# A change to a kernel

A Trainium2 kernel in raw Bass. Each change is traced through the code before it is run; then its result is given, and at the end why.

## The inputs

From the reference program:

~~~python
D_MODEL = 1024
BATCH = 1
SEQ = 256
DEPTH = 2
HEAD_DIM = 64
ROPE_THETA = 10000.0
A_Q_HEADS = 8
A_KV_HEADS = 2
A_WINDOW = 128
A_BLOCK = 128
B_Q_HEADS = 8
B_Q_RANK = 256
B_IDX_HEADS = 8
B_IDX_DIM = HEAD_DIM
B_TOPK_MAX = 256
B_QBLOCK = 128
C_HEADS = 16
C_BLOCK = 256
C_TOPK = 3
C_QCHUNK = 16
D_FF = 4 * D_MODEL
N_EVEN = (DEPTH + 1) // 2
N_ODD = DEPTH // 2
DN_ALPHA = (2 * DEPTH) ** 0.25
DN_BETA = (8 * DEPTH) ** -0.25
LN_EPS = 1e-5
RMS_EPS = 1e-6
AB_WIDTHS = (A_Q_HEADS * HEAD_DIM, A_KV_HEADS * HEAD_DIM, A_KV_HEADS * HEAD_DIM,
             B_Q_RANK, HEAD_DIM, HEAD_DIM, B_IDX_DIM, B_IDX_HEADS)
AB_IN_WIDTH = sum(AB_WIDTHS)
AB_MIX_WIDTH = (A_Q_HEADS + B_Q_HEADS) * HEAD_DIM
C_WIDTH = C_HEADS * HEAD_DIM
N_A_LAYERS = DEPTH // 2
N_B_LAYERS = DEPTH - N_A_LAYERS
HGRN_EXPAND = 128
HGRN_HEADS = D_MODEL // HGRN_EXPAND
HGRN_DK = HGRN_EXPAND
HGRN_DV = D_MODEL // HGRN_HEADS
HGRN_CHUNK = 64
MLA_HEADS = 16
MLA_NOPE = 128
MLA_ROPE = 64
MLA_V = 128
def setup_inputs(seed=0):
    out = dict(first_inputs(seed))
    for name, value in second_inputs(seed + 1).items():
        if name != "x":
            out[name + "_2"] = value
    return out
def setup_inputs(seed=0):
    import zlib
    import numpy as np
    out = dict(_drawn_inputs(seed))
    spreads = {}
    factors = {'ab_q_norm': 8.0,
     'ab_sinks': 6.295,
     'hgrn_norm_2': 3.351,
     'hgrn_g_norm_2': 4.693,
     'mla_norm_2': 8.0,
     'mla_q_norm_2': 8.0,
     'kv_in_norm_2': 8.0,
     'kv_norm_2': 8.0,
     'final_norm_2': 8.807,
     'mlp_norm_2': 4.258}
    for name, (base, spread) in spreads.items():
        noise = np.random.default_rng([zlib.crc32(name.encode()), seed]).standard_normal(out[name].shape)
        drawn = base * np.exp(spread * noise) if base else spread * noise
        out[name] = __import__('jax').numpy.asarray(drawn.astype(out[name].dtype))
    for name, factor in factors.items():
        out[name] = (out[name] * factor).astype(out[name].dtype)
    return out
~~~

## The kernel

This version passes the check below. Parts that the changes do not touch are left out, as marked.

~~~python
import math
import concourse.bass as bass
from concourse import mybir
from contextlib import ExitStack
D = 1024
SEQ = 256
P = 128
TT = SEQ // P
KT = D // P
HD = 64
D_FF = 4 * D
HEADS_A, KV_A, HEADS_B, HEADS_C = 8, 2, 8, 16
# ... lines 13 to 17 left out
ALPHA = (2 * 2) ** 0.25
# ... lines 19 to 22 left out
SLOTS = 4
AB = 0
M0 = AB + 11
CU = M0 + 32
M1 = CU + 16
# ... lines 28 to 31 left out
UNITS = M3 + 32
PAIRS = D_FF // 256
# ... lines 34 to 50 left out
        step = 2.0 ** (math.floor(math.log2(abs(x))) - bits + 1)
# ... lines 52 to 62 left out
def two_block_kernel(nc, stream, ada_w, ada_b, x, x_t, pos, cols, ln_g, ln_b, sinks, g_norm, final_norm,
# ... lines 64 to 69 left out
    with ctx:
# ... lines 71 to 74 left out
        raw = sb("raw", [P, SLOTS, UNIT])
        w_hi = sb("w_hi", [P, SLOTS, UNIT], f32r)
        w_lo = sb("w_lo", [P, SLOTS, UNIT], f32r)
        X = sb("X", [P, TT, D])
        hT = sb("hT", [P, 2, KT, SEQ], f32r)
        hT_hi, hT_lo = hT[:, 0], hT[:, 1]
        R = sb("R", [P, 2, KT, SEQ], f32r)
# ... lines 82 to 84 left out
        ones = sb("ones", [P, P])
# ... lines 86 to 99 left out
        bn = sb("bn", [P, TT, 2, 6])
        mv = sb("mv", [P, TT, 2])
# ... lines 102 to 104 left out
        nmr = sb("nmr", [P, TT])
        rstd = sb("rstd", [P, 16])
# ... lines 107 to 109 left out
        B = [banks[:, i, :] for i in range(8)]
# ... lines 111 to 123 left out
        ada_acc, gate_r = arena(ADAC, 3 * D), arena(GATE, D)
# ... lines 125 to 138 left out
        def adas_before(s_, k=0, part=0):
            return KT * (0, 2, 4, 7)[s_] + SUMS[s_] * k + part
        late_w = [arena(SCR + 5120 + D * i, D) for i in range(2)]
        N = arena(SCR, TT, D)
        rows = arena(SCR + 2048, 2, D)
# ... lines 144 to 158 left out
        H_Q, H_K, H_F, H_V, H_G, H_ST = 0, 2048, 4096, 6144, 8192, 10240
# ... lines 160 to 197 left out
        (ld_const, ld_row, ld_gate, ld_level, ld_bias, ld_sink, ld_vec, ld_pos, ld_x, ld_gn, ld_rope2, ld_fn) = map(sem, (
            "ld_const", "ld_row", "ld_gate", "ld_level", "ld_bias", "ld_sink", "ld_vec", "ld_pos", "ld_x", "ld_gn", "ld_rope2",
            "ld_fn"))
# ... lines 201 to 233 left out
        O_TILES = {"hg": [tile_at(H_F, j) for j in range(8)],
                   "la": [tile_at(L_QN, j) for j in range(8)], "lb": [tile_at(L_QN, 8 + j) for j in range(8)]}
        STAGE = {"hg": (HTF, HTF + 512), "la": (TURNED, TURNED), "lb": (HTF, HTF + 512)}
# ... lines 237 to 242 left out
        def whole(s_, k):
            return [("ada", s_, k, part) for part in range(SUMS[s_])]
        def turn_pair(name, j):
# ... lines 246 to 256 stand in the diff
            s = rest(1) + rest(2) + fills(AB, "N", "h", "plain", [two(cq)]) + [("norm2", cq, AB)]
            s += fills(AB + 1, "N", "h", "plain", [two(A[:, AB_TOK:AB_TOK + 512])]) + rest(3) + [("angles",)]
# ... lines 259 to 270 left out
            for i in range(8 + DUO_LAG):
# ... lines 272 to 276 left out
                if 1 <= i <= KT:
                    s += [("ada_row", i - 1)]
# ... lines 279 to 285 stand in the diff
                taken, parts[:] = parts[:n_], parts[n_:]
                return taken
# ... lines 288 to 299 left out
            for j in range(8):
                u, c = CU + 4 + j, j - 3
                s += score(c) if c >= 0 else []
                s += collect(c - 1) if c >= 1 else []
                s += (exps(c) if c >= 0 else []) + fills(u, "T", "h", "rope", [C_TMP]) + rest(u - 1 + SLOTS)
# ... lines 305 to 317 stand in the diff
            for j in range(4):
                s += fills(HG + 2 + j, "T", "h", "silu", [A[:, H_Q + 512 * j:H_Q + 512 * (j + 1)]]) + rest(HG + 6 + j)
# ... lines 320 to 323 left out
            between = [value(HG + 10 + j, 2 + j) for j in range(2)]
# ... lines 325 to 368 left out
        mod = (sc_c, bi_c)
        LATE = (4, 6)
        RAW = (4, 5, 6)
# ... lines 372 to 382 stand in the diff
        STEPS += bound(6, "rms", ML + 17, own("mlp", 8)) + [("final_row",), ("mlp", 3, M3, None, None)]
        STEPS += bound(7, "final", M3 + 31, None)
# ... lines 385 to 388 left out
        def T_unit(u0, k):
            return u0 + (2 * k - 1 if k else 0)
# ... lines 391 to 454 left out
        def _(pe):
# ... lines 456 to 460 left out
            def claim(b):
                if b in held:
                    pe.wait_ge(*held[b])
# ... lines 464 to 529 left out
            def lead(units):
                for t in range(TT):
                    for i, u in enumerate(units):
# ... lines 533 to 539 left out
                        for k in range(KT):
                            if i == 0 and k % 4 == 0:
                                pe.wait_ge(pair_ready, n["pair"] - 1 + k // 4)
                            at = P * t
                            last = mm3(B[b][:, 256 * t:256 * t + 256], hT_hi[:, k, at:at + P], hT_lo[:, k, at:at + P],
# ... lines 545 to 548 left out
            def down(u, s, lh, ll, first, tiles=range(TT)):
# ... lines 550 to 557 left out
                if TT - 1 in tiles:
                    m.then_inc(unit_done, 1)
# ... lines 560 to 566 stand in the diff
                        wait_second()
                    if between is not None:
# ... lines 569 to 619 left out
            def groups(t):
                n["norm"] += 1
                for j in range(2):
                    if t == 1 and j == 0:
                        n["half"] += 1
                        pe.wait_ge(half_ready, n["half"])
                    else:
                        pe.wait_ge(n_ready, n["norm"])
                    group(2 * t + j, [N[:, t, P * f:P * f + P] for f in range(4 * j, 4 * j + 4)], t == 1 and j == 0)
# ... lines 629 to 664 left out
            def duo_pv(g):
# ... lines 666 to 671 left out
                for t in range(TT):
                    for e in range(2):
                        m = pe.matmul(B[3][64 * e:64 * e + 64, P * t:256], d["v"][e][t],
                                      d["p"][e][:, 0:256] if t == 0 else d["p"][e][:, 256:384], start=t == 0, stop=t == 1,
                                      skip_group_check=True)
# ... lines 677 to 681 left out
            def group_x(b, t, j, by_vector=False):
                pe.wait_ge(y_read, n["y"] + (2 * t + j if n["turned"] == "hg" else 2 * j + t) + 1)
                group(b, [X[:, t, P * f:P * f + P] for f in range(4 * j, 4 * j + 4)], by_vector)
            def among_last(at):
                if at == (1, 0, 1):
                    group_x(2, 0, 0)
# ... lines 688 to 693 stand in the diff
                    group_x(2, 0, 0)
                elif at == (1, 1, 0):
# ... lines 696 to 698 left out
            def qk(k):
                h, bank = head(k), B[4 + k % 2]
# ... lines 701 to 703 left out
                for t in range(TT):
# ... lines 705 to 708 left out
                    m = pe.matmul(bank[:, 256 * t:256 * t + P], ident_b[:, :], causal_b[:, :], start=False, stop=True,
                                  skip_group_check=True)
# ... lines 711 to 728 left out
            def mlp(m, u0, s_gate):
                f0, p0 = n["fill"], n["plain"]
                def up(k, kp, u, s):
# ... lines 732 to 743 left out
                    if not first:
                        for kt in range(KT):
# ... lines 746 to 748 left out
                            for a in range(2):
                                last = pe.matmul(B[2 * kp + a][:, 0:256], wl[:, kt, P * a:P * a + P], hT_hi[:, kt, :],
                                                 start=False, stop=kt == KT - 1, skip_group_check=True)
                        last.then_inc(unit_done, 1)
# ... lines 753 to 759 stand in the diff
                        last = mm3(B[(f0 + kp) % 2][:, 256 * a:256 * a + 256],
                                   wh[:, kt, P * a:P * a + P], wl[:, kt, P * a:P * a + P],
                                   hT_hi[:, kt, :], hT_lo[:, kt, :], kt == 0 and not (late and a), kt == KT - 1)
                    last.then_inc(unit_done, 1)
                def dn(k, kp, u, s, first=False):
                    pe.wait_ge(lo_done, u + 1)
                    pe.wait_ge(u_ready, PAIRS * m + k + 1)
# ... lines 767 to 794 left out
                for b in range(4):
                    held[b] = (gate_read, n["gates"]) if s_gate and b < 2 else (u_sum, PAIRS * (m + 1) - 1 + b // 2)
# ... lines 797 to 803 stand in the diff
                                  stop=False, skip_group_check=True)
                return m
            def slice_rows(b, q0, k, w):
                for q in range(2):
                    at = 32 * (q0 + q)
# ... lines 809 to 811 left out
            def row_columns(s_):
                pe.wait_ge(row_ready, {0: 1, 1: 3}[s_])
                for j in range(4):
                    for q in range(4):
                        r = slice(32 * q, 32 * q + 1)
                        m = pe.matmul(B[q][:, j:j + 1], mod_rows[s_][r, P * j:P * j + P], ones[r, 0:1], start=True, stop=True,
                                      skip_group_check=True)
# ... lines 819 to 824 stand in the diff
                if first:
                    pe.wait_ge(row_ready, 2)
# ... lines 827 to 836 left out
            for step in STEPS:
# ... lines 838 to 840 left out
                elif kind == "finish":
                    if a[0] == 0:
# ... lines 843 to 845 left out
                        for k in range(KT):
                            pe.wait_ge(ld_start[k], 16)
                            for part in range(2):
                                slice_rows(row_bank[0], 2 * part, k, start_w[k][:, D * part:D * part + D]).then_inc(ada_used, 1)
                        row_columns(0)
                    elif a[0] == 1:
                        for q in range(4):
# ... lines 853 to 865 stand in the diff
                        bias_rows(row_bank["gate"], gate_r, 2)
                    for i, k in enumerate(a[1:]):
# ... lines 868 to 990 left out
                elif kind == "bound":
                    b, what, _, _, second, units = a
# ... lines 993 to 995 left out
                    pe.wait_ge(gate_read, n["gates"])
                    if what != "final":
# ... lines 998 to 1004 stand in the diff
                        else:
                            groups(1)
# ... lines 1007 to 1057 left out
        def _(act):
# ... lines 1059 to 1064 left out
            def ahead(u, i=0):
                if isinstance(i, int) and u + SLOTS >= UNITS:
                    return
                v = u + SLOTS
                hi(4 * i + v if not isinstance(i, int) else v, v % SLOTS, i + (v // SLOTS + 1))
            def turned(b, j, scale, bias):
                t = j // 2 % 2
                n["pair"] += 1
                act.wait_ge(pair_turned, n["pair"] - 4)
                for i in range(4):
                    k = 4 * (j % 2) + i
                    ins = act.activation(hTf[:, k, P * t:P * t + P], B[b][:, P * i:P * i + P], ACT.Identity,
                                         scale=scale[:, k:k + 1], bias=bias[:, k:k + 1])
                ins.then_inc(pair_f, 1)
            def normalise(t, rms):
                n["rstd"] += 1
                act.wait_ge(rstd_ready, n["rstd"])
                bias = zero8[:, 0:1] if rms else nmr[:, t:t + 1]
                c = slice(512 * t, D)
                act.activation(N[:, t, c], X[:, t, c], ACT.Identity, scale=rstd[:, t:t + 1], bias=bias).then_inc(n_ready, 1)
# ... lines 1085 to 1123 left out
            def mlp(m, u0, s_ada, s_gate):
                f0 = n["fill"]
                def relu(k, kp, u):
                    act.wait_ge(unit_done, u + 1)
                    if not (isinstance(k, int) and PAIRS * m + k < 2):
                        act.wait_ge(u_ready, k + (PAIRS * m - 1))
# ... lines 1130 to 1133 left out
                relu(0, 0, T_unit(u0, 0))
                ahead(T_unit(u0, 0))
# ... lines 1136 to 1141 stand in the diff
                    act.wait_ge(late_zero, m + 1)
                    act.dma_start(gate_r[0:1, :], ada_b[s_gate:s_gate + 1, 2 * D:3 * D]).then_inc(late_bias, 16)
# ... lines 1144 to 1166 left out
            def load_row(k):
                for part in range(2):
# ... lines 1169 to 1174 stand in the diff
            def gate_rows(b):
                act.wait_ge(gate_ps, n["gates"] + 1)
                act.wait_ge(y_read, 4 * n["gates"]) if n["gates"] else None
# ... lines 1178 to 1186 left out
            for step in STEPS:
# ... lines 1188 to 1335 left out
                elif kind == "turn":
                    name, j = a
                    n["pair"] += 1
                    if j >= 2:
                        act.wait_ge(pair_ready, n["pair"] - 2)
                    elif j == 0:
                        act.wait_ge(pair_ready, n["pair"] - 1)
                        act.wait_ge(roped, n["rope"])
                    act.wait_ge(pair_turned, n["pair"] - 4)
# ... lines 1345 to 1359 stand in the diff
                elif kind == "down":
                    ahead(a[0])
                elif kind == "bound":
                    b, what, last_unit, scales, second, _ = a
                    rms = b >= 4
                    act.wait_ge(pair_ready, n["pair"])
                    def square(t):
                        if what == "lnrms":
                            act.wait_ge(x_ready, TT * n["x"] + t + 1)
                        for h in range(2):
                            if what != "lnrms":
                                act.wait_ge(y_read, 4 * b + 2 * t + h + 1)
                            c = slice(512 * h, 512 * h + 512)
                            ins = act.activation(N[:, t, c], X[:, t, c], ACT.Square, accum_out=ss[:, t, h:h + 1])
                        ins.then_inc(sq_done, 1)
# ... lines 1375 to 1404 left out
                    if what == "lnrms":
# ... lines 1406 to 1412 left out
                        ahead(last_unit - 1)
                        normalise(1, True)
# ... lines 1415 to 1434 stand in the diff
                    mlp(a[0], a[1], a[2], a[3])
                elif kind == "hg_start":
                    act.wait_ge(pair_ready, n["pair"])
                    act.dma_start(A[:, H_E:H_E + LEVELS * P], consts[:, 4 * P:]).then_inc(ld_level, 16)
                    act.dma_start(gn_r, g_norm.partition_broadcast(P)).then_inc(ld_gn, 16)
# ... lines 1440 to 1493 left out
        def _(v):
            n = dict(step=0, plain=0, rope=0, pair=0, e=0, row=0, n=0, gates=0, x=0, y=0, sq=0, root=0, out=0, half=0, f=0, staged=0, u={})
            def link(ins):
                n["step"] += 1
                ins.then_inc(v_step, 1)
                v.wait_ge(v_step, n["step"])
            def mark(ins):
                n["step"] += 1
                ins.then_inc(v_step, 1)
            def root_made():
                n["out"] += 1
                v.wait_ge(root_out, n["out"])
            def variance(t, rms, eps=RMS_EPS):
                if rms:
                    link(v.scalar_tensor_tensor(out=ve[:, t:t + 1], in0=mv[:, t, 0:1], scalar=mv[:, t, 0:1],
# ... lines 1509 to 1522 stand in the diff
                v.wait_ge(pair_f, n["f"])
                link(v.tensor_copy(hi, f))
                v.tensor_tensor(lo, f, hi, ALU.subtract).then_inc(pair_ready, 1)
            def split_tile(t, hi, lo):
                for j in range(2):
                    c = slice(4 * j, 4 * j + 4)
                    split(hTf[:, c, P * t:P * t + P], hi[:, c, P * t:P * t + P], lo[:, c, P * t:P * t + P])
# ... lines 1530 to 1536 left out
            def low(u, s):
                v.wait_ge(hi_done, u + 1)
                v.tensor_tensor(w_lo[:, s, :], raw[:, s, :], w_hi[:, s, :], ALU.subtract).then_inc(lo_done, 1)
            def ada(s, k, part):
# ... lines 1541 to 1543 left out
                    v.wait_ge(ld_bias, 16 * (s + 1))
                else:
                    v.wait_ge(ada_used, adas_before(s, k - 1, part + 1))
# ... lines 1547 to 1553 stand in the diff
                    loads = 16 * (7 * m + 1) if at == 0 else 16 * (m + 1)
                    v.wait_ge(ld_late[at], loads if isinstance(i, int) else 16 * i + (loads + 16))
                    v.wait_ge(late_used, used)
                    v.scalar_tensor_tensor(out=gate_r, in0=late_w[at], scalar=col, in1=gate_r,
                                           op0=ALU.mult, op1=ALU.add).then_inc(late_used, 1)
                def square(k, kp, step, u_free):
                    v.wait_ge(fill_read, k + (p0 + 1))
                    if isinstance(k, int) and k < 2:
                        v.tensor_tensor(u_f[:, kp, :], u_f[:, kp, :], u_f[:, kp, :], ALU.mult).then_inc(u_sum, 1)
                        v.wait_ge(u_sum, k + (PAIRS * m + 1))
                        step -= 1
                    else:
                        v.tensor_tensor(two(u_f[:, kp, :]), banks[:, 2 * kp:2 * kp + 2, 0:256], two(u_f[:, kp, :]),
                                        ALU.add).then_inc(u_sum, 1)
                        v.wait_ge(u_sum, k + (PAIRS * m + 1))
                        v.scalar_tensor_tensor(out=u_f[:, kp, :], in0=u_f[:, kp, :], scalar=0.0, in1=u_f[:, kp, :],
                                               op0=ALU.max, op1=ALU.mult).then_inc(v_step, 1)
                        v.wait_ge(v_step, step + 1)
                    if u_free is not None:
                        v.wait_ge(unit_done, u_free + 1)
                    v.tensor_copy(u_hi[kp], two(u_f[:, kp, :])).then_inc(v_step, 1)
                    v.wait_ge(v_step, step + 2)
                    v.tensor_tensor(u_lo[kp], two(u_f[:, kp, :]), u_hi[kp], ALU.subtract).then_inc(u_ready, 1)
                def low_ahead(u, i=0):
# ... lines 1578 to 1586 stand in the diff
                for u in range(u0, u0 + 3):
                    low_ahead(u)
# ... lines 1589 to 1592 left out
                if m >= 2:
# ... lines 1594 to 1600 left out
                    st = n["step"] - 4
# ... lines 1602 to 1617 left out
                for k in (PAIRS - 2, PAIRS - 1):
                    square(k, k % 2, st, D_unit(u0, k - 2))
                    st += 2
# ... lines 1621 to 1627 stand in the diff
                n["step"], n["plain"] = st, p0 + PAIRS
            def duo_maxima(g):
                b, at = 2 * (g % 2), duo(g)["bank"]
# ... lines 1631 to 1682 left out
            def finish(s):
                v.wait_ge(ada_col, s + 1)
                shift, sc1 = B[3][:, 0:KT], B[3][:, KT:2 * KT]
                by_bank = lambda x_: x_.rearrange("p (b k) -> p b k", b=2) if s < 2 else x_
                if s < 2:
                    shift, sc1 = banks[:, 0:2, 0:4], banks[:, 2:4, 0:4]
                if s == 0:
                    link(v.tensor_scalar(by_bank(sc_c[:, :]), sc1, 1.0, None, ALU.add))
                    v.tensor_copy(by_bank(bi_c[:, :]), shift).then_inc(col_ready, 1)
                else:
                    g = vec[:, COL["ln_g"] + KT * (s - 1):COL["ln_g"] + KT * s]
                    b = vec[:, COL["ln_b"] + KT * (s - 1):COL["ln_b"] + KT * s]
                    link(v.tensor_scalar(by_bank(tmp_c[:, 0, :]), sc1, 1.0, None, ALU.add))
                    link(v.tensor_tensor(sc_c[:, :], tmp_c[:, 0, :], g, ALU.mult))
                    link(v.tensor_tensor(tmp_c[:, 1, :], tmp_c[:, 0, :], b, ALU.mult))
                    v.tensor_tensor(by_bank(bi_c[:, :]), by_bank(tmp_c[:, 1, :]), shift, ALU.add).then_inc(col_ready, 1)
# ... lines 1699 to 1704 stand in the diff
                        for j in range(4):
                            c = slice(2 * j, 2 * j + 2)
# ... lines 1707 to 1820 left out
                elif kind == "index":
# ... lines 1822 to 1827 left out
                    for t in range(TT):
# ... lines 1829 to 1832 left out
                        else:
                            ins = v.scalar_tensor_tensor(out=score[:, c], in0=r, scalar=iw[:, t, h:h + 1],
# ... lines 1835 to 1849 left out
                elif kind == "chosen":
                    link(v.tensor_scalar(chosen_b[:, :], score, TAKEN / 2, NEG, ALU.is_gt, ALU.mult))
                    for t in range(TT):
                        c = slice(256 * t, 256 * t + P)
                        ins = v.tensor_tensor(chosen_b[:, c], chosen_b[:, c], causal_b[:, :], ALU.min)
# ... lines 1855 to 1889 left out
                elif kind == "turn":
                    name, j = a
                    at, c = STAGE[name][j % 2], slice(2 * j, 2 * j + 2)
                    split(two(A[:, at:at + 512]), *(t_[:, c, :] for t_ in TURN_TO[name]))
                elif kind == "bound":
                    b, what, last_unit, _, second, lead = a
                    if b == 0:
# ... lines 1897 to 1912 stand in the diff
                                ins = v.tensor_tensor(X[:, t, c], y[:, :], X[:, t, c], ALU.add)
# ... lines 1914 to 1923 stand in the diff
                        ins = (v.tensor_scalar(N[:, 1, 0:512], X[:, 1, 0:512], rstd[:, 1:2], None, ALU.mult) if rms else
                               v.tensor_scalar(N[:, 1, 0:512], X[:, 1, 0:512], mv[:, 1, 0:1], rstd[:, 1:2],
# ... lines 1926 to 1932 stand in the diff
                        if what == "ln":
                            for k in range(4):
                                ins = v.tensor_scalar(hTf[:, k, q], B[2][:, P * k:P * k + P], a[3][0][:, k:k + 1],
                                                      a[3][1][:, k:k + 1], ALU.mult, ALU.add)
                        else:
                            ins = v.tensor_tensor(hTf[:, c, q], B[bank][:, :].rearrange("p (k s) -> p k s", k=4),
                                                  a[3][0][:, c].unsqueeze(2).to_broadcast([P, 4, P]), ALU.mult)
                        ins.then_inc(staged, 1)
                        n["staged"] += 1
# ... lines 1942 to 1961 stand in the diff
                        link(v.tensor_tensor(ve[:, t:t + 1], ss[:, t, 0:1], ss[:, t, 1:2], ALU.add))
                        v.tensor_scalar(ve[:, t:t + 1], ve[:, t:t + 1], 1.0 / D, RMS_EPS, ALU.mult, ALU.add).then_inc(var_ready, 1)
                        n["root"] += 1
                    def split_part(t, j):
                        c, q = slice(4 * j, 4 * j + 4), slice(P * t, P * t + P)
                        split(hTf[:, c, q], hT_hi[:, c, q], hT_lo[:, c, q])
# ... lines 1968 to 2031 left out
                    if what == "final":
# ... lines 2033 to 2037 left out
                        v.tensor_tensor(N[:, 0, :], N[:, 0, :], rows[:, 0, :], ALU.mult).then_inc(out_ready, 1)
                        residual(1, (1,))
                        row_root(1, True)
                        v.wait_ge(rstd_ready, n["root"])
                        for h in range(2):
                            c = slice(512 * h, 512 * h + 512)
# ... lines 2044 to 2075 stand in the diff
                    mlp(a[0], a[1], a[2], a[3])
                elif kind == "hg_start":
# ... lines 2078 to 2129 left out
                elif kind == "hg_out":
# ... lines 2131 to 2142 left out
                    for i in range(2):
                        rb = rstd[:, 8 * t + 4 * i:8 * t + 4 * i + 4].unsqueeze(2).to_broadcast([P, 4, P])
                        ins = v.tensor_tensor(o[:, 4 * i:4 * i + 4, :], ps[i], rb, ALU.mult)
# ... lines 2146 to 2168 left out
    kt = np.concatenate([ak[:, :64], ak[:, :64], ak[:, 64:], ak[:, 64:], bk, bk, bik, bik], axis=1)
# ... lines 2170 to 2190 left out
    def columns(a):
        return np.asarray(a).reshape(-1, P).T
# ... lines 2193 to 2234 left out
~~~

## The check

Each version is built for the chip and then run in the instruction-level simulator with its race detector on. The run must end, and the outputs must be finite and agree with the reference within bounds. A version can fail by a data race, a semaphore race, a deadlock, NaN or inf, wrong values, a read of memory that it has not written, or a refusal by the build. The simulator fills memory that was never written with NaN and refuses most reads of bytes that still belong to an earlier tile.

## Change 1, to the kernel above

~~~diff
--- before.py
+++ after.py
@@ -246,11 +246,12 @@
             return [("turn", name, j)]
         def rest(u):
             return [("rest", u)]
-        def downs(u0, groups, after=None, tiles=range(TT)):
+        def downs(u0, groups, after=None, tiles=range(TT), held_low=()):
             s, n_ = [], len(groups)
             for j, g in enumerate(groups):
                 if j < n_ - 2:
-                    s += [("down", u0 + j, g, j == 0, tiles)] + (after or {}).get(j, []) + rest(u0 + j + SLOTS)
+                    s += [("down", u0 + j, g, j == 0, tiles)] + (after or {}).get(j, [])
+                    s += [] if j in held_low else rest(u0 + j + SLOTS)
             return s + [("last", u0 + n_ - 2, groups[-2:])]
         def ab_steps():
             cq = A[:, AB_CQ:AB_CQ + 512]
@@ -279,7 +280,7 @@
                 if i == 6:
                     s += rest(AB + 10)
             s += [("rows", 0, 0)]
-            return s + downs(AB + 7, [0, 1, 2, 3], {0: [("row_out", 1)]})
+            return s + downs(AB + 7, [0, 1, 2, 3], {0: [("row_out", 1)], 1: [("finish", 1)]}, held_low=(1,))
         def c_steps():
             parts = [("ada", 3, k, part) for k in range(KT) for part in range(2)]
             def some(n_):
@@ -305,13 +306,13 @@
                 s += (spread(c) if c >= 0 else []) + [("ahead", u)]
                 if j:
                     s += rope(j - 1)
-                s += some(j != 1)
+                s += some(1)
             diag, turned = (lambda c, kind=kind: [(kind, 8 + c)] for kind in ("diag", "turned"))
             half = lambda g: [("half", CU + 12 + g, g)]
             s += score(5) + collect(4) + exps(5) + rope(7) + half(0) + diag(5) + score(6) + exps(6) + turned(5) + half(1)
             s += diag(6) + score(7) + collect(5) + exps(7) + turned(6) + rest(CU + 15) + diag(7) + collect(6) + turned(7)
             s += some(2) + collect(7) + [("rows", 1, 0)]
-            return s + downs(CU + 12, [0, 1, 2, 3], {0: some(1), 1: some(len(parts))}, (1,))
+            return s + downs(CU + 12, [0, 1, 2, 3], {0: some(len(parts))}, (1,), (1,))
         def hg_steps():
             value = lambda u, j: fills(u, "N", "h", "plain", [arena(H_V, TT, D)[:, :, 256 * j:256 * j + 256]])
             s = [("hg_start",)] + value(HG, 0) + rest(HG + 4) + value(HG + 1, 1) + rest(HG + 5)
@@ -372,11 +373,9 @@
         def bound(b, what, last_unit, sb_, second=None, lead=()):
             return [("bound", b, what, last_unit, sb_, second, lead)]
         STEPS = [("start",), ("finish", 0)] + ab_steps()
-        STEPS += [("finish", 1)] + bound(0, "ln", AB + 10, mod) + [
-            ("rows", 0, 1), ("mlp", 0, M0, 2, 1)]
-        STEPS += [("finish", 2)] + bound(1, "ln", M0 + 31, mod, lead=(CU, CU + 1)) + [("gate", 2)] + c_steps()
-        STEPS += [("finish", 3)] + bound(2, "ln", CU + 15, mod) + [
-            ("rows", 1, 1), ("mlp", 1, M1, None, 3)]
+        STEPS += bound(0, "ln", AB + 10, mod) + [("mlp", 0, M0, 2, 1)]
+        STEPS += bound(1, "ln", M0 + 31, mod, lead=(CU, CU + 1)) + [("gate", 2)] + c_steps()
+        STEPS += [("finish", 3)] + bound(2, "ln", CU + 15, mod) + [("mlp", 1, M1, None, 3)]
         STEPS += bound(3, "lnrms", M1 + 31, own("hgrn"), lead=(HG, HG + 1)) + hg_steps()
         STEPS += bound(4, "rms", HG + 19, own("mlp")) + [("mlp", 2, M2, None, None)]
         STEPS += bound(5, "rms", M2 + 31, own("kv_in"), own("mla")) + mla_steps()
@@ -560,7 +559,7 @@
             def down_last(u, rows_, wait_second, between=None):
                 w = [parts_of(u + i, 2) for i in range(2)]
                 order = ([(0, 0, 0), (0, 0, 1), (1, 0, 0), (1, 0, 1), (0, 1, 0), (1, 1, 0), (0, 1, 1), (1, 1, 1)]
-                         if between in (None, among_first)
+                         if between in (None, among_first, among_mod)
                          else [(0, 0, 0), (0, 1, 0), (1, 0, 0), (1, 1, 0), (0, 0, 1), (1, 0, 1), (0, 1, 1), (1, 1, 1)])
                 for i, t, h in order:
                     if (i, t, h) == (1, 0, 0):
@@ -688,6 +687,11 @@
                     group_x(3, 1, 0)
                 elif at == (1, 1, 1):
                     group_x((n["fill"] + 1) % 2, 0, 1)
+            def among_mod(at):
+                if at == (0, 1, 0):
+                    columns(2)
+                elif at == (1, 1, 1):
+                    groups(0)
             def among_first(at):
                 if at == (0, 1, 0):
                     made["raw"] = n["pair"] + 1
@@ -753,7 +757,7 @@
                         return
                     for a, kt in order:
                         if isinstance(k, int) and k == 0 and a == 0 and kt % 4 == 0:
-                            pe.wait_ge(pair_ready, n["pair"] - (0 if kt or m == 2 else 1))
+                            pe.wait_ge(pair_ready, n["pair"] - (0 if kt or m == 2 else 2 if m < 2 else 1))
                         if late and (a, kt) == (1, 0):
                             group_x(2, 1, 1, True)
                             n["y"] += 2 * TT
@@ -797,7 +801,7 @@
                 weights(D_unit(u0, k))
                 pe.wait_ge(u_ready, PAIRS * m + k)
                 down_last(D_unit(u0, k - 1), [(u_hi[j], u_lo[j]) for j in ((k - 1) % 2, k % 2)],
-                          lambda: pe.wait_ge(u_ready, PAIRS * m + k + 1), among_first if m == 2 else None)
+                          lambda: pe.wait_ge(u_ready, PAIRS * m + k + 1), {0: among_mod, 2: among_first}.get(m))
             def bias_rows(b, row, n_):
                 for q in range(n_):
                     m = pe.matmul(B[b][32 * q:32 * q + 32, :], ones[0:1, 0:32], row[0:1, 512 * q:512 * q + 512], start=True,
@@ -819,6 +823,14 @@
                 m.then_inc(ada_col, 1)
                 for q in range(4):
                     held[q] = (col_ready, s_ + 1)
+            def columns(s_):
+                claim(3)
+                pe.wait_ge(ada_used, adas_before(s_, KT))
+                for j in range(2 * KT):
+                    m = pe.matmul(B[3][:, j:j + 1], ada_acc[:, P * j:P * j + P], ones[:, 0:1], start=True, stop=True,
+                                  skip_group_check=True)
+                m.then_inc(ada_col, 1)
+                held[3] = (col_ready, s_ + 1)
             def gate(first=False):
                 if n["y"]:
                     pe.wait_ge(y_read, n["y"] - 2)
@@ -853,13 +865,7 @@
                             claim(q)
                         row_columns(1)
                     else:
-                        claim(3)
-                        pe.wait_ge(ada_used, adas_before(a[0], KT))
-                        for j in range(2 * KT):
-                            m = pe.matmul(B[3][:, j:j + 1], ada_acc[:, P * j:P * j + P], ones[:, 0:1], start=True, stop=True,
-                                          skip_group_check=True)
-                        m.then_inc(ada_col, 1)
-                        held[3] = (col_ready, a[0] + 1)
+                        columns(a[0])
                 elif kind == "gate_sum":
                     if a[0] == 0:
                         pe.wait_ge(ld_gate, 16 * (len(gate_bufs) + 1))
@@ -998,7 +1004,8 @@
                         if what == "lnrms":
                             n["norm"] += 1
                             n["half"] += 1
-                        groups(0)
+                        if b != 1:
+                            groups(0)
                         n["norm"] += what == "lnrms"
                         if units:
                             lead(units)
@@ -1136,6 +1143,8 @@
                 relu(1, 1, T_unit(u0, 1))
                 ahead(T_unit(u0, 1))
                 ahead(D_unit(u0, 0))
+                if m < 2:
+                    load_rows(m, 1)
                 if s_ada:
                     ada_begin(s_ada)
                 if s_gate:
@@ -1169,6 +1178,11 @@
                     if k >= 2:
                         act.wait_ge(ada_used, adas_before(1, k - 2, part + 1))
                     act.dma_start(row_w[k % 2][part], ada_w[1, k, :, D * part:D * part + D]).then_inc(ld_rows[part][k % 2], 16)
+            def load_rows(layer, j):
+                if n["x"]:
+                    act.wait_ge(x_ready, TT * n["x"])
+                act.dma_start(rows[:, 0, :], ln_g[layer, j].partition_broadcast(P)).then_inc(ld_row, 16)
+                act.dma_start(rows[:, 1, :], ln_b[layer, j].partition_broadcast(P)).then_inc(ld_row, 16)
             def row_out(s_):
                 r = slice(0, 64 if s_ == "gate" else P)
                 act.activation(mod_rows[s_][r, :], B[row_bank[s_]][r, :], ACT.Copy).then_inc(row_ready, 1)
@@ -1345,15 +1359,8 @@
                     at = STAGE[name][j % 2]
                     act.activation(A[:, at:at + 512], B[j][:, :], ACT.Copy).then_inc(pair_f, 1)
                 elif kind == "rows":
-                    layer, j = a
-                    if j:
-                        act.wait_ge(pair_turned, n["pair"] - 4)
-                    else:
-                        act.wait_ge(duo_out, 8 * layer + 8)
-                    if n["x"]:
-                        act.wait_ge(x_ready, TT * n["x"])
-                    act.dma_start(rows[:, 0, :], ln_g[layer, j].partition_broadcast(P)).then_inc(ld_row, 16)
-                    act.dma_start(rows[:, 1, :], ln_b[layer, j].partition_broadcast(P)).then_inc(ld_row, 16)
+                    act.wait_ge(duo_out, 8 * a[0] + 8)
+                    load_rows(*a)
                 elif kind == "final_row":
                     act.wait_ge(pair_turned, n["pair"] - 4)
                     act.dma_start(rows[:, 0, :], final_norm.partition_broadcast(P)).then_inc(ld_fn, 16)
@@ -1415,20 +1422,25 @@
                         n["pair"] += 1
                         turned(3, 3, *scales)
                         ahead(last_unit)
-                    for t in range(TT if what != "lnrms" else 0):
-                        if b >= 4 and t == 0:
-                            square(t)
-                        if what != "final" or t == 0:
-                            normalise(t, rms)
-                        if what != "final":
-                            if t == 0 and b < 3:
-                                act.wait_ge(col_ready, b + 2)
-                            if t:
-                                n["pair"] += 1
-                            else:
-                                turned(0, 0, *scales)
-                            turned(2 * t + 1, 2 * t + 1, *scales)
-                            ahead(last_unit - 1 + t)
+                    if what == "final":
+                        square(0)
+                        normalise(0, rms)
+                    if what == "ln":
+                        normalise(0, rms)
+                        act.wait_ge(col_ready, b + 2)
+                        turned(0, 0, *scales)
+                        if b == 2:
+                            normalise(1, rms)
+                        turned(1, 1, *scales)
+                        if b == 1:
+                            ahead(last_unit - 1)
+                        if b != 2:
+                            normalise(1, rms)
+                        n["pair"] += 1
+                        turned(3, 3, *scales)
+                        if b != 1:
+                            ahead(last_unit - 1)
+                        ahead(last_unit)
                     if a[0] < 4:
                         n["x"] += 1
                 elif kind == "mlp":
@@ -1509,14 +1521,29 @@
                                                 in1=mv[:, t, 1:2], op0=ALU.mult, op1=ALU.add))
                     return v.tensor_scalar(ve[:, t:t + 1], ve[:, t:t + 1], eps, None, ALU.add)
                 return v.tensor_scalar(ve[:, t:t + 1], mv[:, t, 1:2], LN_EPS, None, ALU.add)
-            def row_root(t, rms):
+            def row_variance(t, rms):
                 link(v.bn_aggr(mv[:, t, :], bn[:, t, :, :]))
                 variance(t, rms).then_inc(var_ready, 1)
+                n["root"] += 1
+            def row_shift(t):
+                root_made()
+                v.scalar_tensor_tensor(out=nmr[:, t:t + 1], in0=mv[:, t, 0:1], scalar=-1.0,
+                                       in1=rstd[:, t:t + 1], op0=ALU.mult, op1=ALU.mult).then_inc(rstd_ready, 1)
+            def row_root(t, rms):
+                row_variance(t, rms)
                 if not rms:
-                    root_made()
-                    v.scalar_tensor_tensor(out=nmr[:, t:t + 1], in0=mv[:, t, 0:1], scalar=-1.0,
-                                           in1=rstd[:, t:t + 1], op0=ALU.mult, op1=ALU.mult).then_inc(rstd_ready, 1)
-                n["root"] += 1
+                    row_shift(t)
+            def affine(t):
+                if t == 0:
+                    n["row"] += 1
+                    v.wait_ge(ld_row, 32 * n["row"])
+                link(v.tensor_tensor(X[:, t, :], N[:, t, :], rows[:, 0, :], ALU.mult))
+                v.tensor_tensor(X[:, t, :], X[:, t, :], rows[:, 1, :], ALU.add).then_inc(x_ready, 1)
+                n["x"] += 1
+                v.wait_ge(x_ready, n["x"])
+            def normalised():
+                n["n"] += 1
+                v.wait_ge(n_ready, n["n"])
             def split(f, hi, lo):
                 n["pair"] += 1
                 n["f"] += 1
@@ -1547,7 +1574,7 @@
                 v.scalar_tensor_tensor(out=ada_acc[:, c], in0=ada_part(part), scalar=silu_c[:, k:k + 1], in1=ada_acc[:, c],
                                        op0=ALU.mult, op1=ALU.add).then_inc(ada_used, 1)
             def mlp(m, u0, s_ada, s_gate):
-                p0, st = n["plain"], n["step"]
+                p0 = n["plain"]
                 def late(k, used, i=0):
                     at = k if isinstance(i, int) else 0
                     col = silu_c[:, k:k + 1] if isinstance(i, int) else silu_c[:, bass.ds(i + k, 1)]
@@ -1578,9 +1605,13 @@
                     low(4 * i + (u + SLOTS), u % SLOTS)
                 if s_gate:
                     v.memset(gate_r, 0.0).then_inc(late_zero, 1)
-                square(0, 0, st, None)
-                square(1, 1, st + 1, None)
-                st -= 2
+                for k in range(2):
+                    square(k, k, n["step"], None)
+                    n["step"] += 1
+                    if m < 2:
+                        normalised()
+                        affine(k)
+                st = n["step"] - 4
                 if s_ada:
                     zero_acc()
                     v.wait_ge(ld_bias, 16 * (s_ada + 1))
@@ -1621,7 +1652,7 @@
                     if s_ada:
                         for part in range(3):
                             ada(s_ada, KT - PAIRS + k, part)
-                    if T_unit(u0, k) + SLOTS < UNITS:
+                    if T_unit(u0, k) + SLOTS < UNITS and (m or k < PAIRS - 1):
                         low_ahead(T_unit(u0, k))
                     if k < PAIRS - 1 and D_unit(u0, k - 1) + SLOTS < UNITS:
                         low_ahead(D_unit(u0, k - 1))
@@ -1699,6 +1730,8 @@
             for step in STEPS:
                 kind, a = step[0], step[1:]
                 if kind == "finish":
+                    if a[0] == 1:
+                        finish(1)
                     if a[0] == 0:
                         low(0, 0)
                         finish(0)
@@ -1897,16 +1930,32 @@
                         v.wait_ge(ld_x, 16)
                     if b < 4:
                         v.wait_ge(gate_read, b + 1)
+                    def gated(t, h):
+                        if (t, h) == (1, 1):
+                            v.wait_ge(unit_done, last_unit + 1)
+                        else:
+                            v.wait_ge(y_done, 3 * b + 2 * t + h + 1)
+                        c = slice(512 * h, 512 * h + 512)
+                        v.tensor_tensor(N[:, t, c], B[4 + 2 * t + h][:, :], gate_r[:, c], ALU.mult).then_inc(y_read, 1)
+                        n["y"] += 1
+                    def added(t, h):
+                        c = slice(512 * h, 512 * h + 512)
+                        v.wait_ge(y_read, n["y"])
+                        link(v.scalar_tensor_tensor(out=X[:, t, c], in0=X[:, t, c], scalar=ALPHA, in1=N[:, t, c],
+                                                    op0=ALU.mult, op1=ALU.add))
+                        (link if h else mark)(v.bn_stats(bn[:, t, h, :], X[:, t, c]))
                     def residual(t, halves=(0, 1)):
                         for h in halves:
+                            if b < 4:
+                                gated(t, h)
+                                added(t, h)
+                                continue
                             if (t, h) == (1, 1):
                                 v.wait_ge(unit_done, last_unit + 1)
                             else:
                                 v.wait_ge(y_done, 3 * b + (t + 2 * h if b == 6 else 2 * t + h) + 1)
                             y, c = B[4 + 2 * t + h], slice(512 * h, 512 * h + 512)
-                            if b < 4:
-                                ins = v.tensor_tensor(N[:, t, c], y[:, :], gate_r[:, c], ALU.mult)
-                            elif b - 1 in LATE:
+                            if b - 1 in LATE:
                                 ins = v.scalar_tensor_tensor(out=X[:, t, c], in0=y[:, :], scalar=nmr[:, t:t + 1], in1=X[:, t, c],
                                                              op0=ALU.mult, op1=ALU.add)
                             else:
@@ -1914,10 +1963,7 @@
                             ins.then_inc(y_read, 1)
                             n["y"] += 1
                             v.wait_ge(y_read, n["y"])
-                            if b < 4:
-                                link(v.scalar_tensor_tensor(out=X[:, t, c], in0=X[:, t, c], scalar=ALPHA, in1=N[:, t, c],
-                                                            op0=ALU.mult, op1=ALU.add))
-                            if b < 4 or t == 1 and b not in RAW:
+                            if t == 1 and b not in RAW:
                                 (link if h else mark)(v.bn_stats(bn[:, t, h, :], X[:, t, c]))
                     def half(rms):
                         v.wait_ge(rstd_ready, n["root"])
@@ -1926,7 +1972,7 @@
                                                ALU.subtract, ALU.mult))
                         n["half"] += 1
                         ins.then_inc(half_ready, 1)
-                    def stage(bank=2):
+                    def stage(bank=2, last=True):
                         n["pair"] += 1
                         v.wait_ge(pair_turned, n["pair"] - 4)
                         c, q = slice(4, 8) if b in RAW else slice(0, 4), slice(P, 2 * P)
@@ -1942,20 +1988,9 @@
                         v.wait_ge(staged, n["staged"])
                         link(v.tensor_copy(hT_hi[:, c, q], hTf[:, c, q]))
                         v.tensor_tensor(hT_lo[:, c, q], hTf[:, c, q], hT_hi[:, c, q], ALU.subtract).then_inc(pair_ready, 1)
-                        if b not in RAW:
+                        if b not in RAW and last:
                             c = slice(4, 8)
                             split(hTf[:, c, q], hT_hi[:, c, q], hT_lo[:, c, q])
-                    def affine(t):
-                        if t == 0:
-                            n["row"] += 1
-                            v.wait_ge(ld_row, 32 * n["row"])
-                        link(v.tensor_tensor(X[:, t, :], N[:, t, :], rows[:, 0, :], ALU.mult))
-                        v.tensor_tensor(X[:, t, :], X[:, t, :], rows[:, 1, :], ALU.add).then_inc(x_ready, 1)
-                        n["x"] += 1
-                        v.wait_ge(x_ready, n["x"])
-                    def normalised():
-                        n["n"] += 1
-                        v.wait_ge(n_ready, n["n"])
                     def square_root(t):
                         n["sq"] += 1
                         v.wait_ge(sq_done, n["sq"])
@@ -2044,32 +2079,50 @@
                             v.scalar_tensor_tensor(out=N[:, 1, c], in0=X[:, 1, c], scalar=rstd[:, 1:2], in1=rows[:, 0, c],
                                                    op0=ALU.mult, op1=ALU.mult).then_inc(out_ready, 1)
                         continue
-                    for t in range(TT if what != "lnrms" else 0):
-                        residual(t, (0,))
-                        if t == 1 and b == 1:
-                            finish(b + 1)
-                        residual(t, (1,))
-                        if t == 1 and b in (0, 2):
-                            finish(b + 1)
-                        if t == 1 and lead:
-                            split_tile(0, hT_hi, hT_lo)
-                        if b < 4 or t == 1:
-                            row_root(t, b >= 4)
+                    if what == "lnrms":
+                        n["n"] += 1
+                    if what == "ln":
+                        residual(0)
+                        row_variance(0, False)
+                        if b == 1:
+                            row_shift(0)
+                            finish(2)
+                            residual(1, (0,))
+                            split_part(0, 0)
+                            residual(1, (1,))
+                            row_variance(1, False)
+                            split_part(0, 1)
                         else:
-                            square_root(t)
-                        if t == 1:
-                            half(b >= 4)
-                        if t == 1 and what in ("ln", "rms") and not lead:
-                            split_tile(0, hT_hi, hT_lo)
-                    if what != "lnrms":
-                        stage()
-                    if what == "ln":
+                            gated(1, 0)
+                            row_shift(0)
+                            added(1, 0)
+                            residual(1, (1,))
+                            row_variance(1, False)
+                            if b == 0:
+                                split_part(0, 0)
+                            else:
+                                finish(3)
+                        row_shift(1)
+                        half(False)
+                        if b == 1:
+                            low(last_unit - 2 + SLOTS, (last_unit - 2) % SLOTS)
+                        if b == 2:
+                            split_part(0, 0)
+                        if b != 1:
+                            n["pair"] += 1
+                        stage(last=False)
+                        if b != 1:
+                            n["pair"] -= 2
+                            split_part(0, 1)
+                            n["pair"] += 1
+                        split_part(1, 1)
                         v.wait_ge(half_ready, n["half"])
-                        for t in range(TT):
-                            normalised()
-                            affine(t)
-                    else:
-                        n["n"] += 1 if what == "lnrms" else TT
+                        if b == 1:
+                            for t in range(TT):
+                                normalised()
+                                affine(t)
+                        else:
+                            low(last_unit - 2 + SLOTS, (last_unit - 2) % SLOTS)
                     for u in (last_unit + SLOTS - 1, last_unit + SLOTS):
                         low(u, u % SLOTS)
                 elif kind == "mlp":
~~~

### Trace

1. Hunks in order.
- `downs`: new `held_low` skips `rest(u0 + j + SLOTS)`, which is a `w_lo` slot.
- `ab_steps`: `("finish", 1)` after down AB+8, low of AB+12 held.
- `c_steps`: `some` counts change and low of CU+17 is held.
- `STEPS`: `("finish", 1)`, `("finish", 2)` and `("rows", *, 1)` go.
- PE: new `among_mod` (`columns(2)`, `groups(0)`), order list, `pair_ready` threshold minus 2 for m < 2, `columns` as a helper on B[3], `groups(0)` skipped in bound 1.
- ACT: `load_rows` in `mlp` for m < 2, and the bound loop unrolled.
- Vector: `row_variance`/`row_shift`, `affine` and `normalised` hoisted, step counting in `mlp`, T15's `low_ahead` skipped for m = 0, `finish(1)` as a step, `gated`/`added`, `stage(last=False)`, a new bound body.

2. Does every skipped low come back, in unit order? ab: downs from AB+7 give j=1, so AB+12 is skipped. Bound 0 has last_unit AB+10 and `low(last_unit - 2 + SLOTS, ...)` = AB+12, then AB+13 and AB+14. c: CU+17 is skipped, and bound 2 with CU+15 gives CU+17. mlp 0: T15 = M0+29, so M0+33 is skipped, and bound 1 with M0+31 gives M0+33. M0+32 came from D13. `lo_done` rises without a gap.

3. Could PE's `lead((CU, CU+1))` need M0+33 before the vector engine reaches it? Vector work ahead of that low is residuals, `row_variance` and `row_shift` for both tiles, `finish(2)`, `split_part(0, 0)`, `split_part(0, 1)` and `half`. The splits need ACT's `turned(0,0)` and `turned(1,1)`, which need `groups(0)`, issued before lead, and `col_ready` from `finish(2)`. Nothing there needs lead, so there is no cycle.

4. Can `finish(1)` in the middle of the downs starve? PE waits `row_ready` 3. The gate's first use waits 2, and `("row_out", 1)` is the third, placed after down AB+7; ACT reaches it after `ahead(AB+7)`, which needs only that unit. The banks are 0 to 3 while downs use 4 to 7, and `claim(q)` guards each. Vector's `finish(1)` then waits `ada_col` 2 and gives `col_ready` 2, which ACT's bound 0 wants as `b + 2`. The wait for `vec` itself is in omitted lines.

5. `among_mod` in mlp 0. The `held` loop stands before `down_last`: held[3] = (u_sum, 16), since 16·1 − 1 + 1 = 16, so B[3] is claimed after square 15 read it. `columns(2)` waits for all adas, the last of which vector issues right after squares 14 and 15 with no wait on the last downs. At (1,1,1) `groups(0)` needs N tile 0. The order completes (1,0,0) and (1,0,1) first, so the first two `y_done` increments of bound 1 can arrive. Vector then does residual(0), `row_variance(0)`, `row_shift(0)`, and only then `finish(2)`. ACT's normalise(0) waits only on `rstd_ready`. Even if the hook runs ahead of the last matmul, vector's `row_shift(0)` comes before its `unit_done` wait, so no ring forms. ACT's `ahead(last_unit - 1)` needs unit D14, whose final piece (0,1,1) precedes (1,1,1).

6. Does early `split_part(0, 0)` overwrite hT in use? In bound 1 the only remaining matmuls are downs on `u_hi`/`u_lo`; T15 was read before square 15. In bounds 0 and 2, where attention downs may read turned tiles, the splits follow `residual(1, (1,))` and its `unit_done` wait. hTf against the u buffers depends on omitted arena offsets; no printed line makes them overlap.

7. Pair numbering, bounds 0 and 2, base p. `split_part(0,0)` is p+1; n becomes p+2; `stage` takes p+3 and waits for the third turn; minus 2 gives p+1; `split_part(0,1)` is p+2; plus 1 gives p+3; `split_part(1,1)` is p+4. `pair_f` is consumed 1, 2, 3, matching turned 0, 1, 3. Completion order is (0,j0), (1,j0), (0,j1), (1,j1). mlp with m < 2 needs both j0 parts for kt 0, and `n["pair"] - 2` is exactly two increments. kt 4 waits for all. Bound 1 keeps p+1, p+2, p+3, p+4, which is what `lead` counts tile by tile.

8. Step counting in `mlp`. From S: square 0 increments `v_step` once and waits `(S−1)+2` = S+1; n is S+1; affine's link makes S+2; square 1 makes S+3; affine S+4. `st` = S; the k=2 square takes st+4, the true value. Without affines (m ≥ 2) n is S+2 and st = S−2, as before.

9. Deferred affine. Bound 0: normalise(0) and normalise(1) give `n_ready` 2. mlp 0 waits 1 then 2, and `half_ready` is waited in the bound. `ld_row` ≥ 32 covers the full increments of both DMAs. ACT's `load_rows(0, 1)` waits `x_ready` 2, so rows are not overwritten while read. Before it ACT does `ahead(D0)`, needing D0, needing square 0, which precedes affine(0); closed. Bound 1 waits `ld_row` 64; c rows wait `x_ready` 4; mlp 1 loads after 6; bound 3 squares wait 7 and 8. All agree.

10. `gated(1, 0)`, `row_shift(0)`, `added(1, 0)`: `added` waits `y_read` n, so N is complete before its read. The Trainium skill's VectorE page warns that same-engine read-after-write needs a semaphore. STT to `bn_stats` is linked, h=0 statistics are marked and covered by later links, and `row_shift` reads `mv` after its link. The bi_c write by `finish` has only `col_ready`, but stage's read of it comes after later vector steps with waited increments.

11. ACT normalise(1) placement: in bound 2 it precedes turned(1,1), and vector's `row_shift(1)` and `half` precede `split_part(0,0)`. In bounds 0 and 1 it follows turned(1,1). Vector's first split in bound 0 needs only turned(0,0). Neither order blocks.

12. `some`: the remaining ada-3 parts are all taken after down CU+12, before `("finish", 3)`. Bound 2's `finish(3)` follows PE's `columns(3)`. The removed loops' final case keeps square(0) and normalise(0); lnrms keeps its single n increment. How the rms bounds leave early is in omitted lines.

13. Weighing: every counter traced agrees, and the remaining doubts lie in omitted arena offsets. The riskiest new access is `groups(0)` into banks 0 and 1 and hTf during the last down, closed by `held[b] = (gate_read, n["gates"])` with claim. The forecast is a pass.

Verdict before the run: it passes the check (chance of passing: 80 in 100).

### Result

The version passed the check. It also gave the right result on a Trainium2 chip.

## Why change 1 passed

A near version failed with a data race:

~~~text
RaceCondition: Single-core race (core 0)
READ(raw) without proper synchronization with prior op WRITE(raw) that updates raw_full0 to 208, but this READ only waited on raw_full0 >= 192. The prior op is SDMA packets on HWDGE queue of SP (qSPDynamicHW) engines 0,1,2,3,4,5,6,7,8,9,10,11,12,13,14,15 (#63 on engine 0).
Prior Instruction I-98 :  SP DMACopy out=[dt.float32@raw_set:[[8192, 128], [1, 2048]], R64[SP_bcreg0_lo:SP_bcreg0_hi]] in=[dt.float32@stream_set:R[SP_tmp_96][[2048, 128], [1, 2048]], R64[SP_bcreg0_lo:SP_bcreg0_hi]] queue=qSPDynamicHW mode=Copy oob_is_err=True cce_op=AluOpType.bypass single_packet=False ant_dge_precooked=True  update:S[raw_full0]+=16
[cut]
~~~

From that version to this one:

~~~diff
--- before.py
+++ after.py
@@ -1653,5 +1653,5 @@
                         for part in range(3):
                             ada(s_ada, KT - PAIRS + k, part)
-                    if T_unit(u0, k) + SLOTS < UNITS:
+                    if T_unit(u0, k) + SLOTS < UNITS and (m or k < PAIRS - 1):
                         low_ahead(T_unit(u0, k))
                     if k < PAIRS - 1 and D_unit(u0, k - 1) + SLOTS < UNITS:
~~~

The weakest place is the hand-over of `w_lo` work from `mlp(0)` to bound 1. `low(u, s)` reads `raw[:, s, :]` and adds one to `lo_done`, so each unit must be split exactly once.

The new bound body adds `low(last_unit - 2 + SLOTS, ...)`. In bound 1, `last_unit` is M0+31 with M0 = 11, so this is unit 44, slot 0. `low_ahead(T_unit(u0, k))` at k = 15 would split unit M0+29+4 = 44 as well. The guard `(m or k < PAIRS - 1)` drops that call for m = 0 only; m = 1 leads to the `lnrms` bound, which has no such extra low.

The near version lacks the guard. Slot 0's twelfth load (`raw_full0` 192) is unit 44 and its thirteenth (208) is unit 48. The first split's `lo_done` already lets the slot be refilled, and the READ(raw) that relied only on 192 meets unit 48's DMA. The reader is cut from the message; it is likely bound 1's repeated `low`. The refill wait on SP is not printed.

The deciding rule, one split and one `lo_done` per unit, comes from the code; the message confirms the pair of loads.

The trace in hindsight. Step 2 decided it: it paired each skipped low with its replacement, M0+33 included, and this is what the near version breaks. It checked that no low was missing, and did not say what a second one would do.

Step 13 is false in "`groups(0)` into banks 0 and 1 and hTf": `groups` writes PSUM only, and ACT's `turned` writes hTf. The other recounts hold: `u_sum` 16, `st` = S, `pair_ready` minus 2, `ld_row` 32 and 64.

Step 6 rested on omitted arena offsets, step 4 on the omitted wait for `vec`, step 12 on the omitted exit of the rms bounds, and step 2 on the unprinted `D_unit`. The simulator pass settles these doubts for the check, and the right result on the chip covers that run.

To carry over. When a change moves a slot's split from a loop's end into a later step, list the unit numbers on both sides and check that each occurs exactly once, since a repeat also advances the counter that frees the slot.
